# A change to a kernel

A Trainium2 kernel in raw Bass. Each change is traced through the code before it is run; then its result is given, and at the end why.

## The inputs

From the reference program:

~~~python
D_MODEL = 2048
BATCH = 1
SEQ = 512
DEPTH = 1
DEC_BATCH = 8
DEC_SEQ = 1
PAST_LEN = 2048
PAGE_SIZE = 128
D_ATT = D_MODEL // 2
D_LRU = D_MODEL - D_ATT
HEAD_DIM = 128
N_ATT_HEADS = D_ATT // HEAD_DIM
N_LRU_BLOCKS = 8
LRU_BLOCK = D_LRU // N_LRU_BLOCKS
CONV_W = 4
LRU_C = 8.0
D_FF = 4 * D_MODEL
Q_BLOCK = 128
D_IN_COLS = 3 * D_ATT + N_ATT_HEADS + 2 * D_LRU
EPS = 1e-6
NEG_INF = -1e30
kernel_name = 'hymba_rglru_fox_decode_step'
~~~

The reference program's inputs, by name, type and shape:

~~~text
x_prompt: float32 [1, 512, 2048]
x_sample: float32 [8, 1, 2048]
cache_k: float32 [1, 160, 128, 8, 128]
cache_v: float32 [1, 160, 128, 8, 128]
cache_logf: float32 [1, 160, 128, 8]
state_conv: float32 [1, 8, 3, 1024]
state_h: float32 [1, 8, 1024]
page_table: int32 [8, 16]
g_mix: float32 [1, 2048]
w_in: float32 [1, 2048, 5128]
b_f: float32 [1, 8]
w_conv: float32 [1, 4, 1024]
b_conv: float32 [1, 1024]
w_gate_a: float32 [1, 8, 128, 128]
b_gate_a: float32 [1, 1024]
w_gate_x: float32 [1, 8, 128, 128]
b_gate_x: float32 [1, 1024]
lru_lambda: float32 [1, 1024]
g_att_out: float32 [1, 1024]
g_lru_out: float32 [1, 1024]
w_out: float32 [1, 2048, 2048]
g_ffn: float32 [1, 2048]
w_up: float32 [1, 2048, 8192]
w_down: float32 [1, 8192, 2048]
g_final: float32 [2048]
~~~

## The kernel

This version passes the check below. Parts that the changes do not touch are left out, as marked.

~~~python
from contextlib import ExitStack
import concourse.bass as bass
from concourse import mybir
F32 = mybir.dt.float32
F32R = mybir.dt.float32r
I32 = mybir.dt.int32
U32 = mybir.dt.uint32
ALU = mybir.AluOpType
ACT = mybir.ActivationFunctionType
AX = mybir.AxisListType
P = 128
EPS = 1e-6
NEG = -1e30
LRU_C = 8.0
def hymba_step(nc, x_prompt, x_sample, cache_k, cache_v, cache_logf, state_conv, state_h, page_table,
# ... lines 16 to 19 left out
    SEQ, D = x_prompt.shape[1], x_prompt.shape[2]
    NB = x_sample.shape[0]
    T = SEQ + NB
    HT = T // 2
    HB = SEQ - HT
    KD = D // P
# ... lines 26 to 29 left out
    FF = w_up.shape[2]
    CW = w_conv.shape[1]
    TT = SEQ // P
    SCALE = float(HD) ** -0.5
    CH = 8
    CF = 4
    NC = FF // P // CF
    NKS, NVS = 4, 4
    NHH = NH // 2
# ... lines 39 to 46 left out
    COL_F, COL_X, COL_G = 3 * DA, 3 * DA + NH, 3 * DA + NH + NL * P
# ... lines 48 to 53 left out
    PROD = 7
    UPS, DOWNS = PROD * CF // 2, KD // 2
    OPS = UPS + DOWNS
    SLOT = tuple(i % 3 for i in range(UPS)) + (2, 0, 1, 2, 1, 0, 1, 2)
# ... lines 58 to 65 left out
    R_GATT, R_GLRU = R_LAM + NL, R_LAM + 2 * NL
    R_GMIX = R_GLRU + NL
    R_GFFN, R_GFIN = R_GMIX + KD, R_GMIX + 2 * KD
    assert R_GFIN + KD == P
    xT_spill = nc.dram_tensor("xT_spill", [P, KD, T], F32, kind="Internal").ap()
    with ExitStack() as ctx:
# ... lines 72 to 75 left out
        PS = ctx.enter_context(nc.psum_tensor("PS", [P, 8, 512], F32))
# ... lines 77 to 81 left out
        A = sb("A", [P, KD, T])
# ... lines 83 to 90 left out
        WH = [sb(f"WH{s}", [P, 2048], F32R) for s in (1, 0)][::-1]
        WL = [sb(f"WL{s}", [P, 2048], F32R) for s in (1, 0)][::-1]
        ident_r = sb("ident_r", [P, P], F32R)
        ident = ident_r[:, :].bitcast(F32)
        ones = sb("ones", [P, P])
        PRM = sb("PRM", [P, P])
# ... lines 97 to 170 left out
        NMS = sb("NMS", [P, TT], scope=mix_scope)
        SUMS = sb("SUMS", [P, TT], scope=mix_scope)
# ... lines 173 to 178 left out
        SSL, SSA, RSL, RSA, NMEAN, TA, TB = (kr[:, n * T:(n + 1) * T] for n in range(7))
# ... lines 180 to 189 left out
        HH = sb("HH", [P, CF, T], F32R, ffn_scope)
        HL = sb("HL", [P, CF, T], F32R, ffn_scope)
        RS = sb("RS", [P, T], scope=ffn_scope)
        MS = sb("MS", [P, TT + 1], scope=ffn_scope)
        RK = sb("RK", [P, TT + 1], scope=ffn_scope)
# ... lines 195 to 200 left out
        SQ, GA = (tx[:, n * T:(n + 2) * T].rearrange("p (s t) -> p s t", s=2) for n in (0, 3))
        ACC = tx[:, 2 * T:3 * T]
        hf = HF[:, :, :]
        RING_H, RING_L = ([W[0][:, 1024:2048], W[1][:, 0:1024], W[0][:, 0:1024]] for W in (WH, WL))
        RB = [RAW[:, 1 - b // 2, 1024 * (b % 2):1024 * (b % 2 + 1)] for b in range(4)] + [t[:, :] for t in TMP]
        x_scope.close()
        YT = sb("YT", [P, TT, D])
        YS = sb("YS", [NB, D])
# ... lines 209 to 220 left out
        ss_done, root_ready = sem("ss_done"), sem("root_ready")
# ... lines 222 to 252 left out
        ms_read = sem("ms_read")
        acc_sq, acc_used = sem("acc_sq"), sem("acc_used")
# ... lines 255 to 257 left out
        f_sum, f_hi, f_lo, up_done, down_done = sem("f_sum"), sem("f_hi"), sem("f_lo"), sem("up_done"), sem("down_done")
        c_first, scaled_done, combined_done = sem("c_first"), sem("scaled_done"), sem("combined_done")
        d_out = [sem(f"d_out{g}") for g in range(2)]
        yn_ready, y_t, yt_ready, ys_ready, y_out = (
            sem("yn_ready"), sem("y_t"), [sem(f"yt_ready{s}") for s in range(2)], [sem(f"ys_ready{s}") for s in range(2)],
            sem("y_out"))
        inverse_done = sem("inverse_done")
        y_scaled = [sem(f"y_scaled{s}") for s in range(2)]
# ... lines 266 to 274 left out
        def op_count(c, i):
            return OPS * c - UPS + i
# ... lines 277 to 301 left out
        def slot_free(c, i):
            if isinstance(c, int) and c == 0 and i < UPS + 3:
                return tile_done, T_F + (3, 3, 4)[i - UPS]
            prev = max(n for n in range(i - OPS, i) if SLOT[n % OPS] == SLOT[i])
            if prev < 0:
                return down_done, KD * (c - 1) + 2 * (prev + OPS - UPS + 1)
            if prev >= UPS:
                return down_done, KD * c + 2 * (prev - UPS + 1)
            return up_done, up_count(c, prev + 1)
        def op_block(i):
            if i >= UPS:
                return DOWN_BLOCK[i - UPS]
            return BLOCKS[i // PROD][(0, 1, 1, 3, 2, 3, 0)[i % PROD]]
# ... lines 315 to 320 stand in the diff
        def pair_view(pair):
            return PS[:, 2 * pair:2 * pair + 2, 0:HT]
        S_AT = [(4, 0), (4, 128), (5, 0), (6, 0)]
        P_AT = [0, 128, 384, 768]
        PT_BANK = [(4, 0), (5, 0), (6, 0), (6, 256)]
        PT_AT = [0, 512, 896, 1152]
        VALUES_AT = {(1, 21): 0, (2, 21): 4, (3, 21): 8}
        OLDER_AT = {(0, 21): 12}
        MT_PS, MAX_PS = PS[0:NH, 6, P:2 * P], PS[:, 6, 2 * P:2 * P + NH]
        MT_LAST, MAX_LAST = PS[0:NH, 4, 3 * P:4 * P], PS[:, 5, 3 * P:3 * P + NH]
# ... lines 331 to 336 left out
        def _(sp):
            def load_unit(n, half, src, peeled=False):
                slot, w = at(n, half)
                if not peeled:
                    sp.wait_ge(lo_done, 2 * w + slot - 1)
                for part in range(2):
                    load_part(slot, src, part)
            def load_part(slot, src, part):
                raw = RAW[:, slot, :].rearrange("p (k c) -> p k c", c=src.shape[2])
                n = src.shape[1] // 2
                ks = slice(part * n, (part + 1) * n)
                sp.dma_start(raw[:, ks, :], src[:, ks, :]).then_inc(raw_full[slot], 16)
            def cols(view, c):
# ... lines 350 to 354 left out
            for j in range(TT):
                sp.dma_start(XT[:, j, :], x_prompt[0, j * P:(j + 1) * P, :]).then_inc(x_in[j], 16)
                for src, r in rows[3 * j:3 * j + 3]:
                    n = src.shape[0] * src.shape[1] // P
                    sp.dma_start(PRW[r:r + n, :], src.rearrange("a (n q) -> (a n) q", q=P)).then_inc(table_in, 16)
# ... lines 360 to 366 left out
            sp.dma_start(xT_spill, A[:, :, :]).then_inc(spilled, 16)
# ... lines 368 to 387 left out
            def step(i, head, prev, nxt, older=True):
# ... lines 389 to 392 left out
                for q in range(4):
# ... lines 394 to 397 left out
                    if head:
                        src = [lambda: cols(w_in_v, COL_X + P * i), lambda: cols(w_in_v, COL_G + P * i),
# ... lines 400 to 445 left out
            half = hr * (NB + 1) // 2
            sp.dma_start(new_conv_p[0].rearrange("b j (n q) -> (b j n) q", q=P), QB[0:hr, P:2 * P]).then_inc(tail_out, 16)
            sp.dma_start(cv_rows[0:half - hr, :], QB[hr:half, P:2 * P]).then_inc(tail_out, 16)
            sp.dma_start(cv_rows[half - hr:, :], QB[0:half, 2 * P:3 * P]).then_inc(tail_out, 16)
# ... lines 450 to 461 left out
            def block(c, pos, src, after):
                b = LOADS[pos]
                sp.wait_ge(*after)
                src = src()
                sp.dma_start(RB[b].rearrange("p (k c) -> p k c", c=src.shape[2]), src).then_inc(f_raw[b], 16)
# ... lines 467 to 470 left out
            def up_block(c, j, r, after):
                ks, m = ((slice(0, KB), 0), (slice(0, KB), 1), (slice(KB, KD), 1), (slice(KB, KD), 0), (slice(KB, KD), 1))[r]
                block(c, 5 * j + r, lambda: w_up_v[:, ks, bass.ds(P * (CF * c + 2 * j + m), P)], after)
            def up_blocks(c):
                up_block(c, 0, 0, lo_of(c - 1, UPS + 4))
                up_block(c, 0, 1, lo_of(c - 1, UPS + 6))
                up_block(c, 0, 2, lo_of(c - 1, UPS + 5))
                up_block(c, 0, 3, lo_of(c - 1, UPS + 7))
                up_block(c, 1, 1, lo_of(c - 1, UPS + 5))
                up_block(c, 1, 2, lo_of(c - 1, UPS + 5))
# ... lines 481 to 484 left out
            def down_blocks(c):
                if isinstance(c, int) and c == 0:
                    after = [(lo_done, U_F + 3), (lo_done, U_F + 4), (lo_done, U_F + 4), (lo_done, U_F + 4)]
                else:
                    after = [lo_of(c, 5), sums_of(c, 0, 4), lo_of(c, PROD + 5), lo_of(c, PROD + 6)]
                after += [lo_of(c, UPS + 2), lo_of(c, UPS + 1), lo_of(c, UPS + 3), lo_of(c, UPS)]
                for d in range(DOWNS):
                    block(c, 10 + d, lambda: w_down_v[one(c), :, :, 2 * P * d:2 * P * (d + 1)].rearrange("a p k c -> p (a k) c"), after[d])
            down_blocks(0)
# ... lines 494 to 506 stand in the diff
            sp.wait_ge(v_out, NH * 16)
        @block.gpsimd
        def _(pool):
            pool.memset(ident[:, :], 0.0).then_inc(consts_ready, 1)
            pool.memset(ones[:, :], 1.0).then_inc(consts_ready, 1)
            pool.memset(maskneg[:, :].bitcast(F32), 0.0).then_inc(consts_ready, 1)
            pool.wait_ge(consts_ready, 3)
            pool.affine_select(out=ident_r[:, :], in_=ident_r[:, :], compare_op=ALU.not_equal, fill=1.0, base=0,
                               pattern=[[-1, P]], channel_multiplier=1).then_inc(consts_ready, 1)
# ... lines 516 to 520 left out
            pool.affine_select(out=low[:, :], in_=ones[:, :], compare_op=ALU.is_gt, fill=0.0, base=0,
                               pattern=[[-1, P]], channel_multiplier=1).then_inc(masks_ready, 1)
            pool.affine_select(out=tri[:, :], in_=ones[:, :], compare_op=ALU.is_ge, fill=0.0, base=0,
# ... lines 524 to 537 left out
            def square_sum(n):
# ... lines 539 to 541 left out
                dst, w = (SSL, T) if n < NH else (SSA, SEQ)
                pool.tensor_tensor(dst[:, 0:w], dst[:, 0:w], NSQ[n % 2][:, 0:w], ALU.add).then_inc(nsq_used, 1)
            def step(i, first, last):
                for m in range(NPG // 2):
                    def loads():
                        for b in (2 * m + 2, 2 * m + 3):
                            if last and b >= NPG:
                                continue
                            if not first or b >= NKS:
# ... lines 551 to 563 left out
            load_keys(0, 0)
            load_keys(0, 1)
            step(0, True, False)
            with pool.Fori(1, NB - 1) as i:
                step(i, False, False)
            step(NB - 1, False, True)
            for n in range(2, 2 * NH):
                square_sum(n)
            def accumulate(n, j0=0):
                def add(g, s):
# ... lines 574 to 584 stand in the diff
            pool.wait_ge(logf_out, 2 * 16)
            pool.memset(ACC[:, :], 0.0).then_inc(acc_used, 2)
            accumulate(0)
            pool.wait_ge(tail_out, 7 * 16)
            pool.wait_ge(k_out, 16 * NH)
            pool.wait_ge(v_out, 16 * NH)
            accumulate(0, KD // 2 - 2)
            pool.wait_ge(up_done, UPS * (NC - 1))
# ... lines 593 to 598 stand in the diff
                slot, w = at(n, half)
                act.wait_ge(raw_full[slot], 32 * (w + 1))
                if not peeled:
                    act.wait_ge(tile_done, 2 * w + slot - 1 if tiles is None else tiles)
                nc.scalar.activation(WH[slot][:, :], RAW[:, slot, :], ACT.Copy).then_inc(hi_done, 1)
            def tile_wait(n, half):
                slot, w = at(n, half)
                act.wait_ge(tile_done, 2 * w + slot + 1)
                return slot
            def root(g, dst, banks, tiles):
                act.wait_ge(ss_done, g)
                nc.scalar.activation(dst.rearrange("p (a t) -> p a t", a=2), PS[:, banks:banks + 2, 0:HT],
                                     ACT.Sqrt, scale=1.0 / (P * tiles), bias=EPS).then_inc(root_ready, 1)
            def head_hi(k):
                nc.scalar.activation(XH[:, k, 0:T if k >= NH else SEQ], A[:, k, 0:T if k >= NH else SEQ], ACT.Copy,
                                     scale=PRM[:, R_GATT + k:R_GATT + k + 1]).then_inc(xh_ready, 1)
            def head_square(n):
# ... lines 616 to 619 left out
                nc.scalar.activation(NSQ[n % 2][:, 0:w], A[:, k, 0:w], ACT.Square).then_inc(nsq_ready, 1)
# ... lines 621 to 650 left out
            nc.scalar.activation(PRM[:, :], PS[:, 7, 0:P], ACT.Copy).then_inc(table_ready, 1)
            act.wait_ge(ms0_ready, 1)
            nc.scalar.activation(RK0[:, :], MS0[:, :], ACT.Sqrt).then_inc(root0_ready, 1)
# ... lines 654 to 665 left out
            def query_out(n, half, k):
                slot = tile_wait(n, half)
# ... lines 668 to 689 left out
            nc.scalar.activation(FT[:, :, :], PS[:, 6, 0:TT * NH].rearrange("p (j h) -> p j h", j=TT), ACT.Copy,
                                 scale=-1.0 / SCALE).then_inc(cum_ready, 1)
# ... lines 692 to 701 left out
            def gates(h, next_hi, broadcast_query):
# ... lines 703 to 710 left out
                nc.scalar.activation(PR[:, 0:T], PR[:, 0:T], ACT.Exp, scale=CNEG[:, one(h)]).then_inc(decay_done, 1)
                next_hi()
                act.wait_ge(ratio_ready, h + 1)
                nc.scalar.activation(PT[:, 0:T], PT[:, 0:T], ACT.Sqrt).then_inc(root_done, 1)
# ... lines 715 to 718 left out
            def softmax(h):
                act.wait_ge(nm_ready, h + 1)
                for t in range(TT):
                    bank, c = S_AT[t]
                    n = (t + 1) * P
                    ins = nc.scalar.activation(PR[:, P_AT[t]:P_AT[t] + n], PS[:, bank, c:c + n], ACT.Exp,
                                               scale=SCALE, bias=NMS[:, t:t + 1], accum_out=SUMS[:, t:t + 1])
                ins.then_inc(exp_done, 1)
            def transposed(h):
                for n, (c0, c1, bank) in enumerate(((0, 512, 4), (512, 896, 5), (896, 1280, 6))):
                    act.wait_ge(pt_ps, 3 * h + n + 1)
                    nc.scalar.activation(PT[:, c0:c1], PS[:, bank, 0:c1 - c0], ACT.Copy).then_inc(pt_ready, 1)
# ... lines 731 to 746 left out
            def step(i, head, prev, older=True, final=False):
                def broadcast_query():
                    if head:
# ... lines 750 to 752 left out
                        nc.scalar.activation(QB[:, :].rearrange("p (a n) -> p a n", a=2), PS[:, 4:6, :], ACT.Copy,
                                             scale=SCALE).then_inc(qb_ready, 1)
# ... lines 755 to 789 left out
                if head:
# ... lines 791 to 796 left out
                    nc.scalar.activation(XW[:, W3 + SEQ:].rearrange("p (b j) -> p b j", j=CW)[:, :, W3],
                                         PS[:, 2 * slot + 1, HB:HT], ACT.Copy).then_inc(tile_out[slot], 1)
                    split_hi(U_L + 4, 2 * i)
                    for tr, tok, ready, stored, bank, dst in ((ktr_ps, ktok, ktok_ready, k_out, 5, new_k_p),
                                                              (vtr_ps, vtok[:, :, :], vtok_ready, v_out, 6, new_v_p)):
                        act.wait_ge(tr, i + 1)
# ... lines 803 to 876 left out
            def square_out(k):
                act.wait_ge(d_out[0], KD // 2 * (NC - 1) + k + 1)
                act.wait_ge(acc_used, KD + k + 1)
                nc.scalar.activation(SQ[:, k % 2, :], A[:, k, :], ACT.Square).then_inc(acc_sq, 1)
            def ffn_hi(k):
                nc.scalar.activation(XH[:, k, :], A[:, k, :], ACT.Copy,
                                     scale=PRM[:, R_GFFN + k:R_GFFN + k + 1]).then_inc(xh_ready, 1)
            for u in range(CH):
                if u < CH - 1:
                    out_hi(CH + u + 2)
                for a in (2 * u, 2 * u + 1):
                    act.wait_ge(x_final, a + 1)
                    act.wait_ge(acc_used, a + 1)
                    nc.scalar.activation(SQ[:, a % 2, :], A[:, OUT_ORDER[a], :], ACT.Square).then_inc(acc_sq, 1)
# ... lines 891 to 895 left out
            def ring_hi(c, i):
                act.wait_ge(*slot_free(c, i))
                b = op_block(i)
                if i < UPS and i % PROD in (1, 2, 4, 5):
                    act.wait_ge(f_sum, 4 * pair_count(c, i // PROD) + {1: 1, 2: 2, 4: 3, 5: 4}[i % PROD])
                else:
                    act.wait_ge(f_raw[b], load_count(c, op_load(i)))
                nc.scalar.activation(RING_H[SLOT[i]], RB[b], ACT.Copy).then_inc(f_hi, 1)
            def squares(n, sl):
                nc.scalar.activation(hf[:, n, sl], hf[:, n, sl], ACT.Square)
                act.drain()
                nc.scalar.activation(HH[:, n, sl], hf[:, n, sl], ACT.Copy).then_inc(h_ready, 1)
# ... lines 908 to 911 left out
            def up_pair(c, j):
# ... lines 913 to 918 left out
                nc.scalar.activation(hf[:, 2 * j + 1, half[0]], PS[:, 0, 0:HT], ACT.Copy).then_inc(c_first, 1)
# ... lines 920 to 928 left out
            def down(c, first=False):
                if not first:
                    hidden(c, 1, 3)
                for d in range(DOWNS - 1):
# ... lines 933 to 935 left out
                    if first and d == 4:
                        act.wait_ge(t_raw, 3)
                        nc.scalar.activation(XH[:, 0:KB, HT:T], XLF[:, 0:KB, HT:T], ACT.Copy).then_inc(t_hi, 1)
                ring_hi(c + 1, 1)
            def combined_hi(g):
                act.wait_ge(t_raw, g + 1)
                ks = slice(4 * g, 4 * g + 4)
                for n, s in enumerate((1.0, -1.0, -1.0)):
                    nc.scalar.activation(TH[n][:, ks, :], TF[n][:, ks, :], ACT.Copy, scale=s).then_inc(t_hi, 1)
            for n in range(CF):
# ... lines 946 to 949 left out
                if n == CF - 1:
                    ring_hi(0, UPS)
# ... lines 952 to 955 left out
                squares(n, slice(0, T))
# ... lines 957 to 959 left out
            with act.Fori(1, NC - 1) as c:
                for j in range(2):
                    up_pair(c, j)
                down(c)
            for j in range(2):
                up_pair(NC - 1, j)
            hidden(NC - 1, 1, 3)
            def y_rows(k):
                act.wait_ge(y_t, k + 3)
                nc.scalar.activation(YT[:, :, k * P:(k + 1) * P], PS[:, 4 + k % 2, :].rearrange("p (j f) -> p j f", j=TT), ACT.Copy)\
                    .then_inc(yt_ready[k % 2], 1)
            def ys_rows(k):
# ... lines 972 to 979 stand in the diff
                nc.scalar.activation(GA[:, k % 2, :], A[:, k, :], ACT.Copy, scale=PRM[:, R_GFIN + k:R_GFIN + k + 1])\
                    .then_inc(yn_ready, 1)
                if k % 2 == 0 and k:
                    y_rows(k - 2)
                if k % 4 == 3:
# ... lines 985 to 1003 stand in the diff
            def split_lo(n, half):
                slot, w = at(n, half)
                dve.wait_ge(hi_done, 2 * w + slot + 1)
                V.tensor_tensor(WL[slot][:, :], RAW[:, slot, :], WH[slot][:, :].bitcast(F32), ALU.subtract)\
                    .then_inc(lo_done, 1)
            def tile_wait(n, half):
                slot, w = at(n, half)
                dve.wait_ge(tile_done, 2 * w + slot + 1)
                return slot
            def inverse(y, m):
                V.reciprocal(y, y)
                dve.drain()
                V.tensor_tensor(m, m, y, ALU.mult)
                dve.drain()
                V.scalar_tensor_tensor(m, m, -0.5, y, ALU.mult, ALU.mult)
                dve.drain()
                return V.scalar_tensor_tensor(y, m, 1.5, y, ALU.add, ALU.mult)
            def inverse_root(g, y, m, banks, tiles):
                dve.wait_ge(root_ready, g)
                V.tensor_scalar(m.rearrange("p (a t) -> p a t", a=2), PS[:, banks:banks + 2, 0:HT], 1.0 / (P * tiles), EPS,
                                ALU.mult, ALU.add).then_inc(ms_read, 1)
                return inverse(y, m)
# ... lines 1026 to 1042 left out
            V.tensor_scalar(MS0[:, :], MS0[:, :], 1.0 / D, EPS, ALU.mult, ALU.add).then_inc(ms0_ready, 1)
# ... lines 1044 to 1047 left out
            inverse(RK0[:, :], MS0[:, :]).then_inc(inverse_done, 1)
            dve.wait_ge(inverse_done, 1)
            V.tensor_tensor(DG[:, :, :], ident[:, :].unsqueeze(1).to_broadcast([P, TT, P]),
                            RK0[:, 0:TT].unsqueeze(2).to_broadcast([P, TT, P]), ALU.mult)
            V.tensor_scalar(DGS[:, :], ident[0:NB, 0:NB], RK0[0:NB, TT:TT + 1], None, ALU.mult).then_inc(dg_ready, 1)
# ... lines 1053 to 1079 left out
            V.tensor_copy(YF[:, TT + 1, :], PRM[:, R_LAM:R_LAM + NL]).then_inc(yh_ready, 1)
# ... lines 1081 to 1141 left out
            def recurrence(h, meanwhile, final=False, last=False):
# ... lines 1143 to 1150 left out
                V.scalar_tensor_tensor(TH, U, 1.0, TH, ALU.add, ALU.mult).then_inc(ratio_ready, 1)
# ... lines 1152 to 1188 left out
            def maximum(h, rows=MT_PS):
# ... lines 1190 to 1192 left out
                V.tensor_scalar(MD[:, :], ident[0:NH, 0:NH], MR[:, 0:1], None, ALU.mult).then_inc(md_ready, 1)
# ... lines 1194 to 1262 left out
            def next_query(h):
                V.tensor_copy(SELF[:, :], SEL[:, 0, one(h)])
                dve.wait_ge(k_out, 16 * (h + 1))
                V.tensor_copy(qcur[:, :], A[:, one(h), 0:SEQ].rearrange("p a t -> p (a t)")).then_inc(qdf_ready, 1)
            def row_maxima(h):
                dve.wait_ge(s_done, h + 1)
                for t in range(TT):
                    bank, c = S_AT[t]
# ... lines 1271 to 1307 left out
            V.tensor_copy(QS, A[:, 0:NH, SEQ:T]).then_inc(queries_saved, 1)
# ... lines 1309 to 1347 left out
            V.tensor_tensor(MG, prod, PRM[:, R_GATT:R_GATT + NH].unsqueeze(2).to_broadcast([P, NH, NB]), ALU.mult).then_inc(merged, 1)
            V.tensor_tensor(MQ, prod, prod, ALU.mult)
            dve.drain()
            V.tensor_reduce(SSA[:, SEQ:T], MQ.rearrange("p h b -> p b h"), AX.X, ALU.add).then_inc(sample_ss, 1)
# ... lines 1352 to 1355 left out
            def scaled(*tiles):
# ... lines 1357 to 1362 left out
                for a in tiles:
                    k = OUT_ORDER[a]
                    dve.wait_ge(xr_full[a % NXR], 16 * (a // NXR + 1))
                    V.tensor_tensor(A[:, k, :], A[:, k, :], XR[a % NXR], ALU.add).then_inc(xr_used, 1)
            def add_heads(u):
                for m, tmp_t in enumerate((TA, TB)):
# ... lines 1369 to 1373 left out
                    V.tensor_tensor(A[:, k, :], A[:, k, :], tmp_t, ALU.add).then_inc(x_final, 1)
# ... lines 1375 to 1393 left out
            def ring_lo(c, i):
                dve.wait_ge(f_hi, op_count(c, i) + 1)
                V.tensor_tensor(RING_L[SLOT[i]], RB[op_block(i)], RING_H[SLOT[i]].bitcast(F32), ALU.subtract).then_inc(f_lo, 1)
            def hidden_lo(c, n, sl, count):
                dve.wait_ge(h_ready, count)
                V.tensor_tensor(HL[:, n, sl], hf[:, n, sl], HH[:, n, sl].bitcast(F32), ALU.subtract).then_inc(hl_ready, 1)
# ... lines 1400 to 1402 left out
            def sum_1(c, j):
# ... lines 1404 to 1406 left out
                V.tensor_tensor(RB[b[1]], RB[b[1]], RB[b[2]], ALU.add).then_inc(f_sum, 1)
            def sum_2(c, j):
                b = BLOCKS[j]
                dve.wait_ge(f_raw[b[0]], load_count(c, 5 * j))
                dve.wait_ge(f_lo, op_count(c, PROD * j + 1) + 1)
                V.tensor_tensor(RB[b[1]], RB[b[1]], RB[b[0]], ALU.add).then_inc(f_sum, 1)
            def sum_3(c, j):
                b = BLOCKS[j]
                V.tensor_tensor(RB[b[2]], RB[b[2]], RB[b[0]], ALU.add).then_inc(f_sum, 1)
            def sum_4(c, j):
                b = BLOCKS[j]
                dve.wait_ge(f_lo, op_count(c, PROD * j + 3) + 1)
                V.tensor_tensor(RB[b[3]], RB[b[3]], RB[b[1]], ALU.add).then_inc(f_sum, 1)
            def combine(c, j, dst, src, bank, products_done):
                dve.wait_ge(up_done, up_count(c, PROD * j + products_done))
                V.tensor_tensor(dst, src, PS[:, bank, 0:HT], ALU.add).then_inc(combined_done, 1)
            def quarter(j, m, s):
                return hf[:, 2 * j + m, half[s]]
            def scaled_quarter(j, q, src=None):
                m, s = QUARTERS[q]
                dst = quarter(j, m, s)
# ... lines 1428 to 1473 left out
            def add_rows(c, d, m, pair=None):
                pair = (2 if d % 2 == 0 else 0) + m if pair is None else pair
                dve.wait_ge(down_done, KD * c + 2 * d + m + 1)
                rows = A[:, 2 * d + m, :].rearrange("p (a t) -> p a t", a=2)
                V.tensor_tensor(rows, rows, pair_view(pair), ALU.add).then_inc(d_out[pair // 2], 1)
# ... lines 1479 to 1527 left out
            def combined_3(k0):
                if k0 == 0:
                    dve.wait_ge(tile_done, T_F + CF)
# ... lines 1531 to 1559 left out
            ring_lo(0, UPS)
# ... lines 1561 to 1565 left out
            down(0, True)
            with dve.Fori(1, NC - 1) as c:
                for j in range(2):
                    up_pair(c, j)
                down(c)
            for j in range(2):
                up_pair(NC - 1, j)
            last_quarter(NC - 1, 1)
            quarter_lo(NC - 1, 1, 2)
            quarter_lo(NC - 1, 1, 3)
# ... lines 1576 to 1599 stand in the diff
            def products(xh, xl, wh, wl, dsts, kts, insert={}, first=True, last=True, ready=None):
                for n, k in enumerate(kts):
                    if ready and n in ready:
                        pe.wait_ge(*ready[n])
                    for x in (xh, xl):
                        for c in range(2):
                            mm(dsts[c], wh(k), x[:, k, c * HT:(c + 1) * HT], start=first and n == 0 and x is xh, stop=False)
                    for f in insert.get(2 * n, ()):
                        f()
                    for c in range(2):
                        ins = mm(dsts[c], wl(k), xh[:, k, c * HT:(c + 1) * HT], start=False, stop=last and n == len(kts) - 1)
                    if n < len(kts) - 1:
                        for f in insert.get(2 * n + 1, ()):
                            f()
                return ins
            def unit(n, half, tile, tile_half, insert={}, kts=range(KD), first=True, last=True, ready=None):
                slot, w = at(n, half)
                pair, tw = at(tile, tile_half)
                if first:
# ... lines 1619 to 1621 left out
                ins = products(XH, XL, lambda k: WH[slot][:, k * P:(k + 1) * P], lambda k: WL[slot][:, k * P:(k + 1) * P],
                               [PS[:, 2 * pair + c, 0:HT] for c in range(2)], kts, insert, first, last, ready)
# ... lines 1624 to 1646 left out
            def unit_pair(n, kts, base, first=True, last=True, lag=6):
                for t in range(len(kts) + lag):
                    for m, i in ((n, t), (n + 1, t - lag)):
                        if 0 <= i < len(kts):
                            unit(m, 0, m, 0, kts=[kts[i]], ready={0: (xl_ready, base + kts[i] + 1)},
                                 first=first and i == 0, last=last and i == len(kts) - 1)
            def norm_sums(total, banks):
                for c in range(2):
                    ins = mm(PS[:, banks + c, 0:HT], ones[:, :], total[:, c * HT:(c + 1) * HT], start=True, stop=True)
                ins.then_inc(ss_done, 1)
            tr = nc.tensor.transpose
# ... lines 1658 to 1662 left out
            for j in range(TT):
# ... lines 1664 to 1671 left out
                if j == 2:
                    pe.wait_ge(table_in, 16 * 11)
                    tr(PS[:, 7, 0:P], PRW[:, :], ident[:, :]).then_inc(table_t, 1)
# ... lines 1675 to 1685 left out
            mm(PS[:, 6, KD * NB:(KD + 1) * NB], ones[0:NB, :], DGS[:, :], start=True, stop=True).then_inc(rs0_ps, 1)
# ... lines 1687 to 1728 left out
            def query_rows(n, r, bank):
                p = 2 * VQ * (n // 4) + VQ * r
                return mm(PS[p:p + NH, bank, n % 4 * P:(n % 4 + 1) * P], A[:, n, SEQ:T], ident[:, :], start=True, stop=True,
                          skip_group_check=True)
            def first_rows():
# ... lines 1734 to 1737 left out
                for j in range(TT):
                    for r in range(2):
                        ins = mm(PS[VQ * r:VQ * r + NH, 6, j * P:(j + 1) * P], FT[:, j, :], ident[:, :], start=True, stop=True,
                                 skip_group_check=True)
                ins.then_inc(cum_ready, 1)
            unit(U_L - 1, 0, U_L - 1, 0, {17: [first_rows]})
            def values(h, b0, pages):
# ... lines 1745 to 1750 left out
                for b in range(b0, b0 + pages):
                    pe.wait_ge(v_full[b % NVS], 16 * (NPG // NVS * h + b // NVS + 1))
                    for n in range(NH):
                        half, m = n // NHH, n % NHH
                        ins = mm(PS[VQ * m:VQ * m + 1, 7, half * HD:(half + 1) * HD], PP[:, n, b:b + 1],
                                 VR[:, b % NVS, n * HD:(n + 1) * HD], start=b == 0 and half == 0, stop=b == NPG - 1,
                                 skip_group_check=True)
                    ins.then_inc(v_used, 1)
            def value_cols(h):
                pe.wait_ge(vo_saved, h + 1)
                for half in range(2):
                    ins = mm(VO_COLS[:, half * NHH:(half + 1) * NHH], VOS[:, half, :], ident[:, 0:P:VQ], start=half == 0, stop=True,
                             skip_group_check=True)
# ... lines 1764 to 1769 left out
            def scores(h, last=False):
                pe.wait_ge(qdf_ready, h + 1)
                for t in range(TT):
                    bank, c = S_AT[t]
                    n = (t + 1) * P
                    dst = PS[:, bank, c:c + n]
# ... lines 1776 to 1779 left out
            def transpose_probs(h):
                pe.wait_ge(p_norm, h + 1)
                for j in range(TT):
                    bank, c = PT_BANK[j]
# ... lines 1784 to 1822 left out
            def sample_rows():
                pe.wait_ge(ms_read, 2)
# ... lines 1825 to 1828 left out
            def max_rows(i, dst=MT_PS):
                pe.wait_ge(m8_ready, i)
                tr(dst, M8[:, :], ident[:, :]).then_inc(mt_ps, 1)
            def max_all(i, dst=MAX_PS):
                pe.wait_ge(md_ready, i)
                mm(dst, ones[0:NH, :], MD[:, :], start=True, stop=True).then_inc(max_ps, 1)
            def step(i, head, prev, older=True, final=False):
# ... lines 1836 to 1891 left out
                for q in range(4):
                    insert = {n: places(q, n) for n in range(2 * KD)}
                    if final and q == 3:
                        unit(U_L + q, 2 * i, U_L + q, 2 * i, insert, kts=range(NH, KD), last=False).then_inc(xn_freed, 1)
# ... lines 1896 to 1944 left out
            def residual_sums():
                pe.wait_ge(acc_used, KD + 2)
                pe.wait_ge(ms_read, 2)
                for c in range(2):
                    ins = mm(PS[:, 4 + c, 0:HT], ones[:, :], ACC[:, c * HT:(c + 1) * HT], start=True, stop=True)
                ins.then_inc(ss_done, 1)
# ... lines 1951 to 1959 left out
            BANK = (0, 1, 2, 0, 2, 1, 2)
            def up_pair(c, j):
                n = pair_count(c, j)
                for q in range(PROD):
# ... lines 1964 to 1966 left out
                    pe.wait_ge(f_lo, op_count(c, i) + 1)
                    if isinstance(c, int) and c == 1 and j == 0 and q == 0:
                        pe.wait_ge(t_lo, 7)
                    if q == 0:
                        if j == 0:
                            pe.wait_ge(d_out[0], out_count(c, 0, 0))
                        else:
                            pe.wait_ge(scaled_done, scaled_count(n - 1, 0))
                    if j == 0 and q == 2:
                        pe.wait_ge(d_out[0], out_count(c, 0, 1))
# ... lines 1977 to 1988 left out
                    dst = PS[:, BANK[q], 0:HT]
# ... lines 1990 to 2000 left out
            def hidden_wait(c, k):
                if isinstance(c, int) and c == 0:
                    pe.wait_ge(hl_ready, k + 1)
                else:
                    pe.wait_ge(hl_ready, CF + 2 * CF * (c - 1) + (4, 4, 7, 8)[k])
            def down(c):
                for d in range(DOWNS):
                    pe.wait_ge(f_lo, op_count(c, UPS + d) + 1)
                    pairs = (2, 3) if d % 2 == 0 else (0, 1)
                    if isinstance(c, int) and c == 0 and d == 0:
                        pe.wait_ge(ms_read, 3)
                    if isinstance(c, int) and c == 0 and d == 1:
                        for p in range(2):
                            pe.wait_ge(tile_out[p], (T_F + CF - p + 1) // 2)
# ... lines 2015 to 2017 left out
                    if d == 0:
                        if not (isinstance(c, int) and c == 0):
                            pe.wait_ge(d_out[1], out_count(c, 0, 1))
                        for kts in ([0, 1], [2], [3]):
                            for k in kts:
                                hidden_wait(c, k)
                            for m in range(2):
                                ins = down_tile(c, d, m, pairs[m], kts)
                                if kts == [3]:
                                    ins.then_inc(down_done, 1)
                    else:
                        for m in range(2):
                            if d > 1:
                                pe.wait_ge(d_out[pairs[m] // 2], out_count(c, d // 2, m))
                            down_tile(c, d, m, pairs[m], range(CF)).then_inc(down_done, 1)
            def y_rows(j, n):
                bank = 6 + n // 2
                pe.wait_ge(yn_ready, 4 * j + n + 1)
                if not (isinstance(j, int) and 4 * j + n < 2):
                    pe.wait_ge(yt_ready[n % 2], 2 * j + n // 2)
                if n % 2 == 0 and not (isinstance(j, int) and j == 0):
                    pe.wait_ge(ys_ready[bank - 6], j)
                tr(PS[0:NB, bank, (n % 2) * P:(n % 2 + 1) * P], GA[:, n % 2, SEQ:T], ident[:, :])
                for t in range(TT):
                    ins = tr(PS[:, 4 + n % 2, t * P:(t + 1) * P], GA[:, n % 2, t * P:(t + 1) * P], ident[:, :])
                ins.then_inc(y_t, 1)
# ... lines 2044 to 2047 left out
            with pe.Fori(2, NC - 1) as c:
# ... lines 2049 to 2051 left out
            for j in range(2):
                up_pair(NC - 1, j)
            pe.wait_ge(ms_read, 3)
            pe.sem_inc(y_t, 2)
            c = NC - 1
            pe.wait_ge(scaled_done, scaled_count(2 * c - 1, 0))
            pe.wait_ge(combined_done, after_21(2 * c - 1))
            pe.wait_ge(d_out[0], out_count(c, 0, 1))
            pe.wait_ge(d_out[1], out_count(c, 0, 1))
            pe.wait_ge(f_lo, op_count(c, UPS) + 1)
            for kts in ([0, 1], [2], [3]):
                for k in kts:
                    hidden_wait(c, k)
                for m in range(2):
# ... lines 2066 to 2089 stand in the diff
def kernel(**inputs):
    import numpy as np
    import concourse.bacc as bacc
    from concourse.bass_utils import run_bass_kernel_spmd
    a = {n: np.ascontiguousarray(inputs[n]) for n in _INS}
    B, S, D = a['x_prompt'].shape
    NB, S1 = a['x_sample'].shape[:2]
    L, _, _, H, HD = a['cache_k'].shape
    CW1, DL = a['state_conv'].shape[2:]
    outs = [(B, S, D), (NB, S1, D),
# ... lines 2100 to 2103 left out
    args += [nc.dram_tensor(f"out_{i}", s, F32, kind="ExternalOutput").ap() for i, s in enumerate(outs)]
# ... lines 2105 to 2107 left out
~~~

## The check

Each version is built for the chip and then run in the instruction-level simulator with its race detector on. The run must end, and the outputs must be finite and agree with the reference within bounds. A version can fail by a data race, a semaphore race, a deadlock, NaN or inf, wrong values, a read of memory that it has not written, or a refusal by the build. The simulator fills memory that was never written with NaN and refuses most reads of bytes that still belong to an earlier tile.

## Change 1, to the kernel above

~~~diff
--- before.py
+++ after.py
@@ -315,6 +315,14 @@
         def op_load(i):
             return 10 + i - UPS if i >= UPS else 5 * (i // PROD) + {0: 0, 3: 3, 6: 4}[i % PROD]
         half = [slice(0, HT), slice(HT, T)]
+        E0 = KD - 4
+        TOKENS = [slice(0, 2 * P), slice(2 * P, T)]
+        def split_tile(e):
+            return E0 + e % 4, e // 4
+        def split_bank(e):
+            return (0, 2, 1, 3)[e % 4]
+        def added(e):
+            return KD // 2 * (NC - 1) + E0 + e + 1
         QUARTERS = ((0, 0), (1, 1), (0, 1), (1, 0))
         def x_rows(j, c):
             return A[:, 4 * c:4 * c + 4, j * P:(j + 1) * P]
@@ -494,13 +502,14 @@
             with sp.Fori(1, NC) as c:
                 up_blocks(c)
                 down_blocks(c)
-            for j, cols, done in ((2, slice(0, D // 2), 1), (2, slice(D // 2, D), 2), (0, slice(0, D), 1), (3, slice(0, D), 3),
-                                  (1, slice(0, D), 2)):
-                sp.wait_ge(y_scaled[j // 2], done)
+            left, right = slice(0, D // 2), slice(D // 2, D)
+            for j, cols, engine, done in ((0, left, 1, 1), (0, right, 1, 2), (1, left, 1, 3), (1, right, 1, 4),
+                                          (2, left, 1, 5), (3, left, 0, 1), (2, right, 1, 6), (3, right, 0, 2)):
+                sp.wait_ge(y_scaled[engine], done)
                 sp.dma_start(y_prompt[0, j * P:(j + 1) * P, cols], YT[:, j, cols]).then_inc(y_out, 16)
-            sp.wait_ge(y_scaled[0], 3)
+            sp.wait_ge(y_scaled[1], 7)
             sp.dma_start(y_sample[:, 0, :], YS[:, :]).then_inc(y_out, 16)
-            sp.wait_ge(y_out, (TT + 2) * 16)
+            sp.wait_ge(y_out, (2 * TT + 1) * 16)
             sp.wait_ge(logf_out, 2 * 16)
             sp.wait_ge(tail_out, 7 * 16)
             sp.wait_ge(k_out, NH * 16)
@@ -574,11 +583,15 @@
                     pool.wait_ge(acc_sq, g + 1)
                     pool.wait_ge(acc_used, g + 2)
                     pool.tensor_tensor(ACC[:, :], ACC[:, :], SQ[:, s, :], ALU.add).then_inc(acc_used, 1)
-                with pool.Fori(j0, KD // 2 - 1 if n else KD // 2 if j0 else KD // 2 - 2) as j:
+                with pool.Fori(j0, KD // 2 if j0 else KD // 2 - 2) as j:
                     for s in range(2):
                         add(KD * n + 2 * j + s, s)
-                if n:
-                    add(KD * n + KD - 2, 0)
+            def accumulate_split():
+                for n, e in enumerate((0, 1, 2, 4, 5, 6)):
+                    sl = half[e // 4]
+                    pool.wait_ge(acc_sq, KD + E0 + e + 1)
+                    pool.wait_ge(acc_used, KD + E0 + n + 2)
+                    pool.tensor_tensor(ACC[:, sl], ACC[:, sl], SQ[:, e % 2, sl], ALU.add).then_inc(acc_used, 1)
             pool.wait_ge(merge_sub, 1)
             pool.wait_ge(v_used, NPG * NB)
             pool.wait_ge(tail_rows, 1)
@@ -593,6 +606,7 @@
             pool.memset(ACC[:, :], 0.0)
             pool.drain()
             accumulate(1)
+            accumulate_split()
         @block.scalar
         def _(act):
             def split_hi(n, half, tiles=None, peeled=False):
@@ -972,8 +986,26 @@
                 bank = 6 + k % 4 // 2
                 act.wait_ge(y_t, k + 4)
                 nc.scalar.activation(YS[:, k * P:(k + 2) * P], PS[0:NB, bank, 0:2 * P], ACT.Copy).then_inc(ys_ready[bank - 6], 1)
-            for k in range(KD):
-                if k % 2 == 0 and k < KD - 2:
+            def y_split(e):
+                t, h = split_tile(e)
+                act.wait_ge(y_t, E0 + 2 + e + 1)
+                nc.scalar.activation(YT[:, 2 * h:2 * h + 2, t * P:(t + 1) * P],
+                                     PS[:, 4, 2 * P * h:2 * P * (h + 1)].rearrange("p (j f) -> p j f", j=2), ACT.Copy)\
+                    .then_inc(yt_ready[0], 1)
+            def ys_split(t):
+                bank = 6 + t % 4 // 2
+                act.wait_ge(y_t, E0 + 2 + 4 + t - E0 + 2)
+                nc.scalar.activation(YS[:, t * P:(t + 2) * P], PS[0:NB, bank, 0:2 * P], ACT.Copy).then_inc(ys_ready[bank - 6], 1)
+            def square_split(e):
+                t, h = split_tile(e)
+                act.wait_ge(d_out[0], added(e))
+                act.wait_ge(acc_used, KD + E0 + (e + 1 if e < 4 else 4 if e < 6 else e))
+                nc.scalar.activation(SQ[:, e % 2, half[h]], A[:, t, half[h]], ACT.Square).then_inc(acc_sq, 1)
+                act.wait_ge(y_t, E0 + e + 1)
+                nc.scalar.activation(GA[:, e % 2, TOKENS[h]], A[:, t, TOKENS[h]], ACT.Copy, scale=PRM[:, R_GFIN + t:R_GFIN + t + 1])\
+                    .then_inc(yn_ready, 1)
+            for k in range(E0):
+                if k % 2 == 0 and k < E0 - 2:
                     ring_hi(NC - 1, UPS + k // 2 + 1)
                 square_out(k)
                 act.wait_ge(y_t, k + 1)
@@ -985,19 +1017,33 @@
                     ys_rows(k - 3)
                 if k % 4 == 1 and k > 1:
                     ys_rows(k - 3)
-            y_rows(KD - 2)
+                if k in (E0 - 3, E0 - 2):
+                    ring_hi(NC - 1, UPS + k - E0 + DOWNS + 1)
+            square_split(0)
+            y_rows(E0 - 2)
+            square_split(1)
+            ys_rows(E0 - 2)
+            square_split(2)
+            y_split(0)
+            square_split(3)
+            square_split(4)
+            y_split(2)
             act.wait_ge(ms_read, 4)
-            nc.scalar.activation(RK[:, :], MS[:, :], ACT.Sqrt).then_inc(root_ready, 1)
-            y_rows(KD - 1)
-            ys_rows(KD - 2)
-            act.wait_ge(yt_ready[0], KD // 2)
-            act.wait_ge(yt_ready[1], KD // 2)
-            act.wait_ge(ys_ready[0], KD // 4)
-            act.wait_ge(ys_ready[1], KD // 4)
-            act.wait_ge(inverse_done, 2)
-            for j in range(2):
-                nc.scalar.activation(YT[:, j, :], YT[:, j, :], ACT.Copy, scale=RK[:, j:j + 1]).then_inc(y_scaled[0], 1)
-            nc.scalar.activation(YS[:, :], YS[:, :], ACT.Copy, scale=RK[0:NB, TT:TT + 1]).then_inc(y_scaled[0], 1)
+            nc.scalar.activation(RK[:, 0:2], MS[:, 0:2], ACT.Sqrt).then_inc(root_ready, 1)
+            square_split(5)
+            square_split(6)
+            y_split(4)
+            square_split(7)
+            ys_split(E0)
+            y_split(6)
+            act.wait_ge(ms_read, 5)
+            nc.scalar.activation(RK[:, 2:], MS[:, 2:], ACT.Sqrt).then_inc(root_ready, 1)
+            ys_split(E0 + 2)
+            act.wait_ge(yt_ready[0], E0 // 2 + 4)
+            act.wait_ge(yt_ready[1], E0 // 2 + 4)
+            act.wait_ge(inverse_done, 3)
+            for cols in (slice(0, D // 2), slice(D // 2, D)):
+                nc.scalar.activation(YT[:, 3, cols], YT[:, 3, cols], ACT.Copy, scale=RK[:, 3:4]).then_inc(y_scaled[0], 1)
         @block.vector
         def _(dve):
             V = nc.vector
@@ -1576,24 +1622,64 @@
             def y_rows(k):
                 dve.wait_ge(y_t, k + 3)
                 V.tensor_copy(YT[:, :, k * P:(k + 1) * P], PS[:, 5, :].rearrange("p (j f) -> p j f", j=TT)).then_inc(yt_ready[1], 1)
+            def y_split(e):
+                t, h = split_tile(e)
+                dve.wait_ge(y_t, E0 + 2 + e + 1)
+                V.tensor_copy(YT[:, 2 * h:2 * h + 2, t * P:(t + 1) * P],
+                              PS[:, 5, 2 * P * h:2 * P * (h + 1)].rearrange("p (j f) -> p j f", j=2)).then_inc(yt_ready[1], 1)
+            def add_split(e):
+                t, h = split_tile(e)
+                dve.wait_ge(down_done, KD * (NC - 1) + E0 + e + 1)
+                V.tensor_tensor(A[:, t, half[h]], A[:, t, half[h]], PS[:, split_bank(e), 0:HT], ALU.add).then_inc(d_out[0], 1)
+            def scaled_rows(j, cols):
+                V.tensor_scalar(YT[:, j, cols], YT[:, j, cols], RK[:, j:j + 1], None, ALU.mult).then_inc(y_scaled[1], 1)
+            left, right = slice(0, D // 2), slice(D // 2, D)
             V.memset(MS[:, :], 1.0)
-            for k in range(KD):
-                if k % 2 == 0 and k < KD - 2:
+            for k in range(E0):
+                if k % 2 == 0 and k < E0 - 2:
                     ring_lo(NC - 1, UPS + k // 2 + 1)
                 if k % 2 and k > 1:
                     y_rows(k - 2)
                 add_rows(NC - 1, k // 2, k % 2, k % 2)
-            dve.drain()
+                if k in (E0 - 3, E0 - 2):
+                    ring_lo(NC - 1, UPS + k - E0 + DOWNS + 1)
+            add_split(0)
+            y_rows(E0 - 1)
+            add_split(1)
+            add_split(2)
+            y_split(1)
+            add_split(3)
+            add_split(4)
             dve.wait_ge(ss_done, 4)
-            V.tensor_scalar(MS[:, 0:TT], PS[:, 0, 0:TT], 1.0 / D, EPS, ALU.mult, ALU.add)
+            V.tensor_scalar(MS[:, 0:2], PS[:, 7, 2 * P:2 * P + 2], 1.0 / D, EPS, ALU.mult, ALU.add).then_inc(ms_read, 1)
+            y_split(3)
+            dve.wait_ge(root_ready, 4)
+            inverse(RK[:, 0:2], MS[:, 0:2]).then_inc(inverse_done, 1)
+            add_split(5)
+            dve.wait_ge(inverse_done, 2)
+            dve.wait_ge(yt_ready[0], E0 // 2 + 2)
+            dve.wait_ge(yt_ready[1], E0 // 2 + 2)
+            scaled_rows(0, left)
+            add_split(6)
+            scaled_rows(0, right)
+            y_split(5)
+            add_split(7)
+            scaled_rows(1, left)
+            scaled_rows(1, right)
+            y_split(7)
+            dve.wait_ge(ss_done, 5)
+            V.tensor_scalar(MS[:, 2:TT], PS[:, 0, 2:TT], 1.0 / D, EPS, ALU.mult, ALU.add)
             V.tensor_scalar(MS[0:NB, TT:TT + 1], PS[0:NB, 0, TT:TT + 1], 1.0 / D, EPS, ALU.mult, ALU.add).then_inc(ms_read, 1)
-            dve.wait_ge(root_ready, 4)
-            inverse(RK[:, :], MS[:, :]).then_inc(inverse_done, 1)
-            dve.wait_ge(inverse_done, 2)
-            dve.wait_ge(yt_ready[0], KD // 2)
-            dve.wait_ge(yt_ready[1], KD // 2)
-            for j, cols in ((2, slice(0, D // 2)), (2, slice(D // 2, D)), (3, slice(0, D))):
-                V.tensor_scalar(YT[:, j, cols], YT[:, j, cols], RK[:, j:j + 1], None, ALU.mult).then_inc(y_scaled[1], 1)
+            dve.wait_ge(root_ready, 5)
+            inverse(RK[:, 2:], MS[:, 2:]).then_inc(inverse_done, 1)
+            dve.wait_ge(inverse_done, 3)
+            dve.wait_ge(yt_ready[0], E0 // 2 + 4)
+            dve.wait_ge(yt_ready[1], E0 // 2 + 4)
+            scaled_rows(2, left)
+            scaled_rows(2, right)
+            dve.wait_ge(ys_ready[0], KD // 4)
+            dve.wait_ge(ys_ready[1], KD // 4)
+            V.tensor_scalar(YS[:, :], YS[:, :], RK[0:NB, TT:TT + 1], None, ALU.mult).then_inc(y_scaled[1], 1)
         @block.tensor
         def _(pe):
             mm = nc.tensor.matmul
@@ -2066,24 +2152,63 @@
                     ins = down_tile(c, 0, m, m, kts)
                     if kts == [3]:
                         ins.then_inc(down_done, 1)
-            for t in range(2, KD):
+            for t in range(2, E0):
                 if t % 2 == 0:
                     pe.wait_ge(f_lo, op_count(c, UPS + t // 2) + 1)
                 pe.wait_ge(d_out[0], out_count(c, t // 2, t % 2))
                 down_tile(c, t // 2, t % 2, t % 2, range(CF),
                           {2: [lambda: y_rows((t - 2) // 4, (t - 2) % 4)]}).then_inc(down_done, 1)
-            def token_sums(src, first):
-                for t in range(TT):
-                    mm(PS[:, 0, t:t + 1], src[:, t * P:(t + 1) * P], ones[:, 0:1], start=first and not t, stop=not first,
-                       skip_group_check=True)
-                return mm(PS[0:NB, 0, TT:TT + 1], src[:, SEQ:T], ones[:, 0:1], start=False, stop=not first, skip_group_check=True)
-            y_rows(CH // 2 - 1, 2)
-            pe.wait_ge(d_out[0], KD // 2 * (NC - 1) + KD - 1)
-            pe.wait_ge(acc_used, 2 * KD + 1)
-            token_sums(ACC[:, :], True)
-            pe.wait_ge(acc_sq, 2 * KD)
-            token_sums(SQ[:, (KD - 1) % 2, :], False).then_inc(ss_done, 1)
-            y_rows(CH // 2 - 1, 3)
+            def token_sums(src, tiles, dst, first):
+                for t in tiles:
+                    ins = mm(dst[:, t:t + 1], src[:, t * P:(t + 1) * P], ones[:, 0:1], start=first and t == tiles[0], stop=not first,
+                             skip_group_check=True)
+                if TT - 1 in tiles:
+                    ins = mm(dst[0:NB, TT:TT + 1], src[:, SEQ:T], ones[:, 0:1], start=False, stop=not first, skip_group_check=True)
+                return ins
+            def y_split(e):
+                t, h = split_tile(e)
+                bank = 6 + t % 4 // 2
+                pe.wait_ge(yn_ready, E0 + e + 1)
+                pe.wait_ge(yt_ready[e % 2], E0 // 2 + e // 2)
+                if h:
+                    if t % 2 == 0:
+                        pe.wait_ge(ys_ready[bank - 6], E0 // 4)
+                    tr(PS[0:NB, bank, (t % 2) * P:(t % 2 + 1) * P], GA[:, e % 2, SEQ:T], ident[:, :])
+                for j in (2 * h, 2 * h + 1):
+                    ins = tr(PS[:, 4 + e % 2, j * P:(j + 1) * P], GA[:, e % 2, j * P:(j + 1) * P], ident[:, :])
+                ins.then_inc(y_t, 1)
+            def half_sums():
+                pe.wait_ge(ys_ready[1], E0 // 4)
+                pe.wait_ge(acc_used, KD + E0 + 5)
+                token_sums(ACC[:, :], (0, 1), PS[:, 7, 2 * P:2 * P + 2], True)
+                pe.wait_ge(acc_sq, KD + E0 + 4)
+                token_sums(SQ[:, 1, :], (0, 1), PS[:, 7, 2 * P:2 * P + 2], False).then_inc(ss_done, 1)
+            def split_products(e, insert):
+                t, h = split_tile(e)
+                i = UPS + t // 2
+                pe.wait_ge(f_lo, op_count(c, i) + 1)
+                pe.wait_ge(d_out[0], added(e - 4) if e >= 4 else added(-2 if e % 2 == 0 else -1))
+                dst = PS[:, split_bank(e), 0:HT]
+                for k in range(CF):
+                    w = slice((2 * k + t % 2) * P, (2 * k + t % 2 + 1) * P)
+                    mm(dst, RING_H[SLOT[i]][:, w], HH[:, k, half[h]], start=k == 0, stop=False)
+                    mm(dst, RING_H[SLOT[i]][:, w], HL[:, k, half[h]], start=False, stop=False)
+                    for f in insert.get(k, ()):
+                        f()
+                    ins = mm(dst, RING_L[SLOT[i]][:, w], HH[:, k, half[h]], start=False, stop=k == CF - 1)
+                ins.then_inc(down_done, 1)
+            split_products(0, {1: [lambda: y_rows(E0 // 4 - 1, 2)]})
+            split_products(1, {1: [lambda: y_rows(E0 // 4 - 1, 3)]})
+            for e in range(2, 8):
+                split_products(e, {1: [lambda: y_split(e - 2)], 0: [half_sums] if e == 5 else []})
+            pe.wait_ge(ms_read, 4)
+            y_split(6)
+            pe.wait_ge(d_out[0], added(7))
+            pe.wait_ge(acc_used, KD + E0 + 8)
+            token_sums(ACC[:, :], (2, 3), PS[:, 0, :], True)
+            pe.wait_ge(acc_sq, KD + E0 + 8)
+            token_sums(SQ[:, 1, :], (2, 3), PS[:, 0, :], False).then_inc(ss_done, 1)
+            y_split(7)
 _INS = ['x_prompt', 'x_sample', 'cache_k', 'cache_v', 'cache_logf', 'state_conv', 'state_h', 'page_table',
         'g_mix', 'w_in', 'b_f', 'w_conv', 'b_conv', 'w_gate_a', 'b_gate_a', 'w_gate_x', 'b_gate_x', 'lru_lambda',
         'g_att_out', 'g_lru_out', 'w_out', 'g_ffn', 'w_up', 'w_down', 'g_final']
~~~

### Trace

**Step 1. Hunks in order.**
- Helpers: `E0`=12, `TOKENS` = 0:256 and 256:520, `split_tile`, `split_bank`, `added`.
- sp: eight half-row stores and one YS store, gated by `y_scaled`.
- pool: `accumulate(1)` shortened; `accumulate_split` adds half columns of SQ to ACC.
- act: the k loop stops at 12; new `square_split`, `y_split`, `ys_split`; RK is rooted in two parts; act scales only row 3.
- dve: the loop stops at 12; `add_split`, split copies, two MS/RK passes, scaling of rows 0 to 2 and YS; a `dve.drain()` is removed.
- pe: tiles 12..15 become eight half-token products in banks 0 to 3; `half_sums` uses bank 7 columns 256:258; final sums use bank 0 columns 2..4.

**Step 2. Sizes.** T=520, HT=260, KD=16, NC=16, UPS=14, DOWNS=8. Products e=0..3 are tiles 12..15 on columns 0:260; e=4..7 are the same tiles on 260:520. TOKENS[1] starts at 256, so GA for e≥4 also reads A columns 256:260 from e-4. `added(e)` = 120+12+e+1, a later count of the same in-order `d_out[0]`, which covers them.

**Step 3. Product banks.** e=0..7 use banks 0,2,1,3,0,2,1,3. Earlier, even tiles held banks 0,1 and odd ones 2,3. e=0 and e=2 wait `added(-2)`=131, the add of tile 10; e=1 and e=3 wait 132, tile 11; e≥4 waits `added(e - 4)`, the previous reader of that bank. Each product increments `down_done` once, and `add_split` waits 240+12+e+1. No bank is written while dve reads it.

The weight slice `(2 * k + t % 2) * P` matches a ring slot laid out as four k blocks of 256 columns, and the largest end is 1024. Stationary F32R ring against moving F32R HH/HL gives 128 partitions by 260 fp32, inside one bank. Hidden readiness was waited for all four k in the preceding tile-0/1 code.

**Step 4. Ring weights.** act and dve emit operations UPS+1..UPS+5 at k=0,2,..,8, then `UPS + k - E0 + DOWNS + 1` = UPS+6 at k=9 and UPS+7 at k=10. None is skipped, so `op_count` stays aligned. Their slots are 1 and 2. Previous users are UPS+4 and UPS+3, so the `down_done` thresholds are 10 and 8 past 240: tiles 9 and 7, already issued. Both slots then remain live through e=7 with no rewrite.

**Step 5. ACC and SQ.** The memset gives 2 and the first pass 16, so `acc_used`=18. The second pass runs j=0..5, reaching 30 after g=27. Pool split n waits 30+n, and `acc_sq` 28+e+1; act has then made 16+12+e+1 squares. Exact.

Slot reuse in act: e=0 waits 29 (g=26 consumed), e=1 waits 30 (g=27), e=2 waits 31 (e=0), e=3 waits 32 (e=1). e=4,5 write only columns 260:520, last read by g=26,27. e=6 waits 34, which is n=3, e=4; e=7 waits 35, e=5. All closed.

**Step 6. Do sums lose columns 256:260?** ACC receives e=0,1,2 there and never e=3. The last sum reads `SQ[:, 1, :]` over 256:520. e=5 and e=7 write SQ slot 1 only from 260, so 256:260 still holds e=3's squares and 260:520 holds e=7's. Every feature tile is included once. `half_sums` reads 0:256 after `acc_used` 33 (e=0,1,2) and `acc_sq` 32 (e=3); simultaneous work on half 1 touches disjoint bytes.

**Step 7. PSUM sums.** Bank 7 previously received sample transposes; `ys_rows` for 2, 6 and 10 make `ys_ready[1]`=3, which `half_sums` waits for. Its first matmul alone has start, clearing the bank's bits; column 1 then overwrites, and the SQ pass adds. The Trainium skill's PSUM page states this clear-then-overwrite rule per bank and quadrant. No bank-7 transpose falls between the passes. The open product group at e=5 is in bank 2, outside that zero region.

dve reads columns 256:258 and raises `ms_read` to 4; PE waits for that before `y_split(6)` returns to bank 7. Final sums start at t=2 in bank 0 after `added(7)`, past the e=4 read of that bank; columns 3 and 4 start with clear bits. Sound.

**Step 8. Transposes.** `y_t` begins at 2 and is 14 after twelve rows, then 14+e+1. Copies wait that value. GA reuse waits 13+e, meaning e-2 was transposed. PE waits `yt_ready[e % 2]` ≥ 6+e//2, meaning e-2's bank 4 or 5 was copied. Sample rows: e=4,5 use bank 6 after `ys_ready[0]`=3; `ys_split(12)` waits 20, e=5 done. e=6,7 use bank 7; `ys_split(14)` waits 22. Lambdas over `e` are called inside the same iteration, so late binding does no harm.

**Step 9. Deadlock walk.** Products 0 and 1 insert rows 10 and 11; their `yn_ready` 11 and 12 come from the finished act loop. Product 2 needs `yn_ready` 13 and `yt_ready[0]` 6: `square_split(0)` and `y_rows(10)` precede anything needing product 2. Product 4 needs `yn_ready` 15 and `yt_ready[0]` 7, given by `square_split(2)` and `y_split(0)`.

dve waits `ss_done` 4 after add 4. PE reaches `half_sums` in product 5 needing only e≤3 squares, so it proceeds. act then gets `ms_read` 4 and gives root 4; dve inverts, adds 5 and scales. Products 6 and 7 need `yn_ready` 17 and 18: squares 4 and 5 are available. At the end dve's `y_split(7)` waits 22, after PE's final sums; those need square 7, which needs add 7, issued earlier. PE's `y_split(7)` needs `yt_ready[1]` 9, supplied by dve's e=5 copy. No cycle.

**Step 10. Removed drain.** Could the MS memset still be in flight when MS is rewritten? dve first waits `ss_done` 4, which follows `acc_sq` 32, hence act's wait on `added(3)`, an increment by a dve add issued after the memset. The skill's PSUM page calls the VectorE queue strict FIFO and says engine-attached updates fire on completion, so that later increment covers the memset. Column 4 beyond NB rows remains 1.0 for the square root.

RK columns 0:2 and 2:5 have separate root and inverse counts, 4/2 and 5/3. The drains inside `inverse` remain, and `inverse_done` is waited before RK serves as scalar.

**Step 11. Output.** Rows 0,1 are complete at `yt_ready` 8 on both engines: six full copies plus e=0,2 or e=1,3. Rows 2,3 need 10. `y_scaled[1]` rises 1..7: row 0, row 1, row 2 halves, YS; act gives 1,2 for row 3. The sp tuples match, and nine stores give `y_out` 144 = (2·4+1)·16. YS waits both `ys_ready` at 4. New names could collide with names in omitted lines; nothing printed shows one.

**Step 12. Weighing.** No count, bank or column disagrees. The riskiest access is the sum in bank 7, shared with sample rows; it is closed by `pe.wait_ge(ys_ready[1], E0 // 4)` before and `pe.wait_ge(ms_read, 4)` after. The expected result is that the version passes.

Verdict before the run: it passes the check (chance of passing: 88 in 100).

### Result

The version passed the check. It also gave the right result on a Trainium2 chip.

## Why change 1 passed

A near version failed with a data race:

~~~text
PsumBankConflict: PSUM bank conflict (core 0): DVE READ(PS) and the earlier PE WRITE(PS) both use PSUM bank 6, partitions 0-31, and nothing orders them: the earlier instruction is PE instruction #18584 and engine DVE is only synchronized with PE instructions through #18578.
Prior Instruction I-14366 :  PE Matmult wait:S[ys_ready0]>=3 out=[dt.float32@PS_set+3072:[[4096, 8], [1, 128]]] in=[dt.float32@ident_r_set:[[128, 128], [1, 128]], dt.float32@TXF_set+2072:[[12480, 128], [1, 8]]] start_tensor_calc=True stop_tensor_calc=True is_transpose=True tile_size=(128, 32) tile_position=(0, 0) 
[cut]
~~~

From that version to this one (the hunks that bear on the fault; 5 others are left out):

~~~diff
--- before.py
+++ after.py
@@ -1650,18 +1651,18 @@
             add_split(3)
             add_split(4)
+            dve.wait_ge(ss_done, 4)
+            V.tensor_scalar(MS[:, 0:2], PS[:, 7, 2 * P:2 * P + 2], 1.0 / D, EPS, ALU.mult, ALU.add).then_inc(ms_read, 1)
             y_split(3)
-            add_split(5)
-            dve.wait_ge(ss_done, 4)
-            V.tensor_scalar(MS[:, 0:2], PS[:, 6, 2 * P:2 * P + 2], 1.0 / D, EPS, ALU.mult, ALU.add).then_inc(ms_read, 1)
-            add_split(6)
             dve.wait_ge(root_ready, 4)
             inverse(RK[:, 0:2], MS[:, 0:2]).then_inc(inverse_done, 1)
+            add_split(5)
             dve.wait_ge(inverse_done, 2)
             dve.wait_ge(yt_ready[0], E0 // 2 + 2)
             dve.wait_ge(yt_ready[1], E0 // 2 + 2)
             scaled_rows(0, left)
+            add_split(6)
+            scaled_rows(0, right)
             y_split(5)
             add_split(7)
-            scaled_rows(0, right)
             scaled_rows(1, left)
             scaled_rows(1, right)
@@ -2178,8 +2179,9 @@
                 ins.then_inc(y_t, 1)
             def half_sums():
+                pe.wait_ge(ys_ready[1], E0 // 4)
                 pe.wait_ge(acc_used, KD + E0 + 5)
-                token_sums(ACC[:, :], (0, 1), PS[:, 6, 2 * P:2 * P + 2], True)
+                token_sums(ACC[:, :], (0, 1), PS[:, 7, 2 * P:2 * P + 2], True)
                 pe.wait_ge(acc_sq, KD + E0 + 4)
-                token_sums(SQ[:, 1, :], (0, 1), PS[:, 6, 2 * P:2 * P + 2], False).then_inc(ss_done, 1)
+                token_sums(SQ[:, 1, :], (0, 1), PS[:, 7, 2 * P:2 * P + 2], False).then_inc(ss_done, 1)
             def split_products(e, insert):
                 t, h = split_tile(e)
@@ -2199,5 +2201,6 @@
             split_products(1, {1: [lambda: y_rows(E0 // 4 - 1, 3)]})
             for e in range(2, 8):
-                split_products(e, {1: [lambda: y_split(e - 2)], 3: [half_sums] if e == 5 else []})
+                split_products(e, {1: [lambda: y_split(e - 2)], 0: [half_sums] if e == 5 else []})
+            pe.wait_ge(ms_read, 4)
             y_split(6)
             pe.wait_ge(d_out[0], added(7))
~~~

The weakest point is the pair of PSUM columns that DVE reads in the middle of the products: `V.tensor_scalar(MS[:, 0:2], PS[:, 7, 2 * P:2 * P + 2], ...)`. Sample transposes use the same bank. Two lines keep it ordered. `pe.wait_ge(ys_ready[1], E0 // 4)` holds the sums until act has emptied bank 7. `pe.wait_ge(ms_read, 4)` holds `y_split(6)`, the next transpose into bank 7, until DVE has read. Between them no transpose goes into bank 7: the sample rows of `y_split(4)` and `y_split(5)` go to bank 6.

The near version put the sums in bank 6 and had no wait for `ms_read` 4 on PE. The message prints a PE transpose waiting `ys_ready0` >= 3, with output at PS+3072 (6·512, bank 6 column 0) and input at TXF+2072 (3·520+512, GA slot 0, token 512). That is `y_split(4)`, inserted in product 6, after `half_sums` in product 5. Before its read of bank 6, DVE had waited for PE only as far as the end of product 5 (`add_split(5)`, then `ss_done` 4), so nothing ordered the two. The message prints no DVE instruction, but `PS[:, 6, 2 * P:2 * P + 2]` is DVE's only read of bank 6 in the printed tail. Five matmuls of product 6 stand between the end of product 5 and that transpose, which fits #18578 and #18584.

The columns differ (0:128 against 256:258). The Trainium skill's PSUM page and the message both judge by bank and quadrant, not by address.

The trace in hindsight. Step 7 decided it. Its two quoted waits, recounted, bracket bank 7: `ys_ready[1]` reaches 3 from `ys_rows` of 2, 6 and 10, and `ms_read` reaches 4 at the DVE read. Steps 5, 8 and 9 recount correctly (`acc_used` 30 to 36, `y_t` 15 to 22, no cycle).

Step 10 infers from FIFO order that a later increment covers the memset. The race detector accepted the order without the drain; on the chip only the right result of that run is known.

The sizes of step 2 follow from printed lines; steps 3 and 4 take part of the weight layout and earlier readiness from left-out lines. The pass settles those and the possible name collisions of step 11.

To carry over. When a small reduction is parked in spare columns of a PSUM bank that PE also writes for other work, check that PE waits for the reader before its next write anywhere in that bank and quadrant, and that the bank's previous reader is waited for first.
